# Mixer with MLP, then two modulated differential-attention, convolution and pooling layers

A Trainium2 kernel in Tile, and a series of changes to it. Each change is traced through the code, then its result is given.

Weights arrive as raw tiles on the sync queue. ScalarE and VectorE split them into hi and lo F32R parts, and TensorE sums three products per tile into PSUM banks of tag acc. Side work such as wmod, ctx_norm, modulated and att_chain is written as generators: spawn gives each a rate in steps per tick, wtiles calls tick once per kb, and drain steps each generator it is given to its end. Most large activations share the 26 SBUF slots of tag s4, and gates, keys and values and layer results pass through DRAM tiles. Tile adds the semaphores from the order in which the code is traced, so a generator's write must be traced before the read that uses it.

## The inputs

The reference program's inputs, by name, type and shape:

~~~text
x: float32 [1, 256, 2048]
p: float32 [1, 1, 256, 256]
norm_mix_pre: float32 [1, 2048]
norm_mix_post: float32 [1, 2048]
norm_mlp_pre: float32 [1, 2048]
norm_mlp_post: float32 [1, 2048]
w_in: float32 [1, 2048, 4656]
conv_w: float32 [1, 4, 1024]
conv_b: float32 [1, 1024]
lru_wa: float32 [1, 16, 64, 64]
lru_ba: float32 [1, 16, 64]
lru_wx: float32 [1, 16, 64, 64]
lru_bx: float32 [1, 16, 64]
lru_lambda: float32 [1, 1024]
cmp_pe_k: float32 [1, 32, 64]
cmp_w1_k: float32 [1, 2048, 256]
cmp_w2_k: float32 [1, 256, 64]
cmp_pe_v: float32 [1, 32, 64]
cmp_w1_v: float32 [1, 2048, 256]
cmp_w2_v: float32 [1, 256, 64]
rel_bias: float32 [32, 16]
gnorm_lru: float32 [1, 1024]
gnorm_nsa: float32 [1, 1024]
w_out: float32 [1, 2048, 2048]
mlp_w1: float32 [1, 2048, 8192]
mlp_w2: float32 [1, 8192, 2048]
ple_gate: float32 [1, 2048, 2048]
ple_proj: float32 [1, 256, 2048]
c_2: float32 [1, 2048]
ctx_2: float32 [1, 256, 2048]
c_ctx_2: float32 [2048]
w_mod_2: float32 [2, 2048, 6144]
b_mod_2: float32 [2, 6144]
norm_g_2: float32 [2, 2048]
w_in_2: float32 [2, 2048, 6656]
lambda_q1_2: float32 [2, 64]
lambda_k1_2: float32 [2, 64]
lambda_q2_2: float32 [2, 64]
lambda_k2_2: float32 [2, 64]
subln_g_2: float32 [2, 128]
w_pool_2: float32 [2, 4, 128, 128]
pool_scale_2: float32 [2, 512]
w_dw_2: float32 [2, 31, 512]
b_dw_2: float32 [2, 512]
conv_ln_g_2: float32 [2, 512]
conv_ln_b_2: float32 [2, 512]
w_pw2_2: float32 [2, 512, 512]
w_out_2: float32 [2, 2048, 2048]
final_g_2: float32 [2048]
~~~

## The kernel

This version passes the check below. Parts that the changes do not touch are left out, as marked.

~~~python
import math
from contextlib import ExitStack
import numpy as np
import concourse.bass as bass
from concourse import mybir
from concourse._compat import with_exitstack
F32 = mybir.dt.float32
F32R = mybir.dt.float32r
I32 = mybir.dt.int32
AF = mybir.ActivationFunctionType
OP = mybir.AluOpType
AX = mybir.AxisListType
PSUM = bass.MemoryType.PSUM
DRAM = bass.MemoryType.DRAM
P = 128
D = 2048
EPS = 1e-6
GELU_C = math.sqrt(2.0 / math.pi)
NCMP = 15
LW = 384
POOL_HW = (1, 2, 4, 8)
VCOLS = [
# ... lines 23 to 26 left out
VOFF = {}
# ... lines 28 to 31 left out
NV = _o
class Act:
    def __init__(self, hi, lo):
        self.hi, self.lo = hi, lo
    def st(self, k, m):
        s = slice(m * P, (m + 1) * P)
        return self.hi[k // 4][:, k % 4, s], self.lo[k // 4][:, k % 4, s]
    def mv(self, k):
        return self.hi[k // 4][:, k % 4, :], self.lo[k // 4][:, k % 4, :]
class Kern:
    def __init__(self, tc, ctx, a):
        self.tc, self.nc, self.a = tc, tc.nc, a
        pool = lambda name, **kw: ctx.enter_context(tc.tile_pool(name=name, bufs=1, **kw))
# ... lines 45 to 52 left out
    def nm(self, s):
        self.uid += 1
        return f"{s}_{self.uid}"
    def s4(self, shape, dt=F32, n="s"):
        return self.sp.tile([P] + list(shape), dt, name=self.nm(n), tag="s4", bufs=NS4)
    def t2(self, role, shape=(512,), dt=F32, bufs=2):
        return self.tp.tile([P] + list(shape), dt, name=self.nm(role), tag=role, bufs=bufs)
    def sm(self, n=8, p=P):
        return self.tp.tile([p, n], F32, name=self.nm("sm"), tag=f"sm{n}", bufs=SMB.get(n, 4))
    def bank(self, tag, bufs):
        return self.pp.tile([P, 512], F32, name=self.nm(tag), tag=tag, bufs=bufs)
    def acc(self):
        return self.bank("acc", 3)
    def ms(self):
        return self.bank("ms", 2)
    def spawn(self, gen, rate):
        b = [gen, rate, 0.0]
        self.bg.append(b)
        return b
# ... lines 72 to 77 left out
    def step(self, b):
        if next(b[0], self) is self:
            self.bg.remove(b)
    def drain(self, *bs):
        for b in bs:
            while b in self.bg:
                self.step(b)
    def vec(self, name, i=0, n=1):
        o = VOFF[name] + i
        return self.V[:, o:o + n]
    def mm(self, out, l, r, start, stop):
        return self.nc.tensor.matmul(out, l, r, start=start, stop=stop, skip_group_check=True)
    def tr(self, out, in_):
        return self.nc.tensor.transpose(out, in_, self.ident)
    def act(self, out, in_, f=AF.Copy, **kw):
        return self.nc.scalar.activation(out, in_, f, **kw)
    def tt(self, out, a, b, op):
        return self.nc.vector.tensor_tensor(out, a, b, op)
    def ts(self, out, a, s1, s2, o0, o1=OP.bypass):
        if s2 is None:
            return self.nc.vector.tensor_scalar(out, a, s1, None, o0)
        return self.nc.vector.tensor_scalar(out, a, s1, s2, o0, o1)
    def stt(self, out, a, s, b, o0, o1):
        return self.nc.vector.scalar_tensor_tensor(out, a, s, b, o0, o1)
    def rsqrt(self, out, v, t):
# ... lines 103 to 113 left out
    def rms_r(self, ss, n, width, mul=1.0):
# ... lines 115 to 117 left out
        return r
    def load(self, out, src, eng=None):
        return (eng or self.nc.sync).dma_start(out, src)
    def wtiles(self, src, kbs=None):
        kbs = range(src.shape[0]) if kbs is None else kbs
        for kb in kbs:
            hi, lo = self.split(self.raw(src[kb]))
            for kk in range(2):
                yield kb * 2 + kk, hi[:, kk * 512:(kk + 1) * 512], lo[:, kk * 512:(kk + 1) * 512]
            self.tick()
    def raw(self, src):
        t = self.wp.tile([P, 1024], F32, name=self.nm("raw"), tag="raw", bufs=NRAW)
        t = t[0:src.shape[0], 0:src.shape[1]]
        self.load(t, src)
        return t
    def split(self, raw):
        w = raw.shape[-1]
        hi = self.wp.tile([P, 1024], F32R, name=self.nm("wh"), tag="wh", bufs=NWS)
        lo = self.wp.tile([P, 1024], F32R, name=self.nm("wl"), tag="wl", bufs=NWS)
        self.act(hi[:, :w], raw)
        self.tt(lo[:, :w], raw, hi[:, :w].bitcast(F32), OP.subtract)
        return hi, lo
# ... lines 140 to 148 left out
    def lin2(self, stream, n, x, k0=0):
        pss = [self.acc(), self.acc()]
        for i, (k, wh, wl) in enumerate(stream):
            xh, xl = x.mv(k - k0)
            for ct in range(4):
                o = pss[ct // 2][:, (ct % 2) * 256:(ct % 2 + 1) * 256]
                c = slice(ct * P, (ct + 1) * P)
                first = self.mm(o, wh[:, c], xh, i == 0 and ct % 2 == 0, False)
                if i == 0:
                    if ct % 2 == 0:
                        head = first
                    else:
                        self.after(first, head)
                self.mm(o, wh[:, c], xl, False, False)
                self.mm(o, wl[:, c], xh, False, i == n - 1)
        return pss
    def after(self, later, earlier):
        self.tc.add_manual_dep(
# ... lines 167 to 169 left out
    def place(self, y, i):
        y.hi[i], y.lo[i] = self.s4([4, 256], F32R, "yh"), self.s4([4, 256], F32R, "yl")
    def new_act(self, n):
        return Act([self.s4([4, 256], F32R, "ah") for _ in range(n // 4)],
                   [self.s4([4, 256], F32R, "al") for _ in range(n // 4)])
    def tsplit(self, src, ch, x, k, scale=None, bias=None):
        ps = self.ms()
        for i in range(2):
            for m in range(2):
                self.tr(ps[:, i * 256 + m * P:i * 256 + (m + 1) * P], src(m, ch + i))
        hi, lo = x.hi[k // 4], x.lo[k // 4]
        if scale is None:
            h, l = hi[:, k % 4:k % 4 + 2, :], lo[:, k % 4:k % 4 + 2, :]
            p3 = ps.rearrange("p (c t) -> p c t", c=2)
            self.act(h, p3)
            self.tt(l, p3, h.bitcast(F32), OP.subtract)
            return
        for i in range(2):
            h, l = hi[:, k % 4 + i, :], lo[:, k % 4 + i, :]
            s = ps[:, i * 256:(i + 1) * 256]
            if bias is None:
                self.act(h, s, AF.Identity, scale=scale(ch + i))
                self.stt(l, s, scale(ch + i), h.bitcast(F32), OP.mult, OP.subtract)
            else:
                v = self.t2("tcc", [256])
                self.ts(v, s, scale(ch + i), bias(ch + i), OP.mult, OP.add)
                self.act(h, v)
                self.tt(l, v, h.bitcast(F32), OP.subtract)
    def vsplit(self, h, l, v):
        self.act(h, v)
        self.tt(l, v, h.bitcast(F32), OP.subtract)
    def bcast_row(self, src, c):
        t = self.t2("bc")
        self.load(t, src[c * 512:(c + 1) * 512].partition_broadcast(P))
# ... lines 204 to 207 left out
    def keep(self, n):
        self.kept += n
        return self.K[:, self.kept - n:self.kept]
    def setup(self):
        nc, a = self.nc, self.a
        self.K, self.kept = self.cp.tile([P, 48], F32, name="kept"), 0
        c = lambda shape, n, dt=F32: self.cp.tile(shape, dt, name=n)
# ... lines 215 to 228 left out
    def setup_mod(self):
        self.AB = [self.cp.tile([P, 2, 2, 16], F32, name=f"ab{l}") for l in range(2)]
        self.gates = [self.dp.tile([2, D], F32, name=f"gate{l}") for l in range(2)]
        self.sT = self.cp.tile([P, 16, 32], F32, name="sT")
        self.nc.gpsimd.memset(self.sT, 0.0)
        for r, n in enumerate(("c", "c_ctx")):
            v = self.vec(n, 0, 16)
            th = self.sm(16)
            self.act(th, v, AF.Tanh, scale=0.5)
            self.stt(th, th, 1.0, v, OP.add, OP.mult)
            self.ts(self.sT[:, :, r], th, 0.5, None, OP.mult)
        self.sel = self.cp.tile([P, 2, 32], F32, name="sel")
        self.nc.gpsimd.memset(self.sel, 0.0)
        for r in range(2):
            self.nc.gpsimd.memset(self.sel[:, r, r:r + 1], 1.0)
    def setup2(self):
        a = self.a
        self.load(self.cos, a["cos"])
        self.load(self.sin, a["sin"])
        self.load(self.pcorr, a["pcorr"])
        self.lamt, self.subln = [], []
        for l in range(2):
            li = 0.8 - 0.6 * math.exp(-0.3 * l)
            lv = self.t2("B", [4, 64])
            self.load(lv, a["lambdas"][l].partition_broadcast(P))
            lq = self.t2("D", [2, 64])
            self.tt(lq, lv[:, 0:2, :], lv[:, 2:4, :], OP.mult)
            ls = self.sm(2)
            self.nc.vector.tensor_reduce(ls, lq, AX.X, OP.add)
            le = self.sm(2)
            self.act(le, ls, AF.Exp)
            lt = self.keep(1)
            self.tt(lt, le[:, 0:1], le[:, 1:2], OP.subtract)
            self.ts(lt, lt, li, None, OP.add)
            self.lamt.append(lt)
            sb = self.cp.tile([P, P], F32, name=f"subln{l}")
            self.load(sb, a["subln"][l].partition_broadcast(P))
            self.ts(sb, sb, 0.5 * (1.0 - li), None, OP.mult)
            self.subln.append(sb)
    def wmod_tiles(self, l, parts):
        def load(part, hf, k):
            c0 = part * 2048 + hf * 1024
            w = self.wp.tile([P, 1024], F32, name=self.nm("wmt"), tag="wmod", bufs=NWM)
            self.load(w, self.a["w_mod"][l, k * P:(k + 1) * P, c0:c0 + 1024])
            return w
# ... lines 274 to 278 left out
    def b_mod(self, l, part, hf):
        bt = self.wp.tile([P, 1024], F32, name=self.nm("wmb"), tag="wmod", bufs=NWM)[0:1]
# ... lines 281 to 283 left out
    def wmod(self, l, parts, by_vector, ns=2):
        tiles = self.wmod_tiles(l, parts)
        for part in parts:
            ps = None if by_vector else self.bank("wm", 1)
            for hf in range(2):
                acc = [self.s4([1024], n="wacc") for _ in range(ns)] if by_vector else None
                for k in range(16):
                    w = next(tiles)
                    yield
                    if not by_vector:
                        self.wmm(ps, hf, self.sT[:, k, :], w, k == 0, False)
                        continue
                    for r in range(ns):
                        s = self.sT[:, k, r:r + 1]
                        if k == 0:
                            i = self.ts(acc[r], w, s, None, OP.mult)
                        else:
                            i = self.stt(acc[r], w, s, acc[r], OP.mult, OP.add)
                        self.tc.keep_in_program_order(i)
                bt = self.b_mod(l, part, hf)
                yield
                if by_vector:
                    ps = ps or self.bank("wm", 1)
                    for r in range(ns):
                        self.wmm(ps, hf, self.sel[:, r, :], acc[r], r == 0, False)
                for r in range(ns):
                    self.wmm(ps, hf, self.sel[0:1, r, :], bt, False, r == ns - 1)
            yield
            self.wmod_out(l, part, ps)
            yield
        for r in range(2 if 1 in parts else 0):
            A = self.AB[l][:, 0, r, :]
            self.stt(A, A, 1.0, self.vec("norm_g", 16 * l, 16), OP.add, OP.mult)
    def wmod_out(self, l, part, ps):
        sb = self.t2("wsb", bufs=1)
        self.act(sb, ps)
        if part == 2:
            for r in range(2):
                self.load(self.gates[l][r].rearrange("(h q n) -> q h n", h=2, q=4),
                          sb[r:r + 97:32, :].rearrange("q (h n) -> q h n", h=2))
            return
        pt = self.bank("wm", 1)
        for b in range(4):
            self.tr(pt[:, b * P:(b + 1) * P], sb[:, b * P:(b + 1) * P])
        p6 = pt.rearrange("p (h b q r) -> p r h q b", h=2, b=2, q=4)
        for r in range(2):
            for h in range(2):
                o = self.AB[l][:, 1 - part, r, h * 8:h * 8 + 8].rearrange("p (q b) -> p q b", q=4)
                self.nc.vector.tensor_copy(o, p6[:, r, h])
    def wmods(self):
        while self.mod0 in self.bg:
            yield
        yield from self.wmod(1, (0, 1), True)
        yield from self.wmod(0, (2,), True)
    def wmm(self, ps, hf, l, r, start, stop):
        for q in range(4):
            self.nc.tensor.matmul(ps[32 * q:32 * q + 32, hf * 256:(hf + 1) * 256], l, r[:, q * 256:(q + 1) * 256],
                                  start=start, stop=stop, skip_group_check=True, tile_position=(0, 32 * q))
    def bias_tables(self):
        a, nc = self.a, self.nc
        self.load(self.vmask, a["vmask"])
        self.load(self.anyc, a["anyc"])
        rb = self.t2("rb", [16], bufs=1)
        self.load(rb[0:32, :], a["rel_bias"])
        nc.gpsimd.memset(rb[32:33, :], 1.0)
        oh = self.s4([LW + 512], n="oh")
        self.load(oh[0:33, :], a["onehot"])
        yield
        ps = self.ms()
        self.mm(ps[0:16, 0:LW], rb[0:33, :], oh[0:33, 0:LW], True, True)
        sb = self.t2("D", [LW])
        self.act(sb[0:16, :], ps[0:16, 0:LW])
        yield
        ps = self.ms()
        for b in range(4):
            self.mm(ps[:, b * 16:(b + 1) * 16], oh[0:33, LW + b * P:LW + (b + 1) * P], rb[0:33, :], True, True)
        sd = self.t2("sc", [4, 16])
        self.act(sd, ps[:, 0:64].rearrange("p (b h) -> p b h", b=4))
        yield
        td = self.dp.tile([4, P, 16], F32, name="bias_t")
        self.load(td.rearrange("b p h -> p b h"), sd, nc.gpsimd)
        td = td.rearrange("b p h -> (b p) h")
        self.cb = self.cp.tile([P, 2, NCMP, 16], F32, name="cb")
        for m in range(2):
            for n in range(NCMP):
                d0 = 255 + m * P - 16 * n - 31
                self.load(self.cb[:, m, n, :], td[d0:d0 + P, :], nc.gpsimd)
        self.bias_d = self.dp.tile([16, P, LW], F32, name="bias_d")
        for h in range(0, 16, 4):
            self.load(self.bias_d[h:h + 4], sb[h:h + 4, None, :].to_broadcast([4, P, LW]))
            yield
    def gelu2(self, x, sq, t):
        self.act(sq, x, AF.Square)
        self.ts(sq, sq, 0.044715, 1.0, OP.mult, OP.add)
        self.tt(sq, sq, x, OP.mult)
        self.act(t, sq, AF.Tanh, scale=GELU_C)
        self.stt(t, t, 1.0, x, OP.add, OP.mult)
    def compress(self, kcv, which):
        nc = self.nc
        S = self.s4([4, 256], n="kcs")
# ... lines 384 to 397 left out
        for kb in range(4):
            raw = self.raw(self.a[f"cmp_w1_{which}"][kb])
            yield
            for cc in range(4):
                c, h = kb * 4 + cc, cc % 2
                nc.tensor.matmul(hps[64 * h:64 * h + 60, 0:256], blk[:, c, :], raw[:, cc * 256:(cc + 1) * 256],
                                 start=c < 2, stop=c > 13, skip_group_check=True, tile_position=(0, 64 * h))
        hsb, sel = self.t2("xc", [256]), self.t2("tb", [60])
        nc.vector.memset(hsb, 0.0)
# ... lines 407 to 418 left out
    def first_front(self):
# ... lines 420 to 422 left out
        for i in range(4):
            self.load(xT[i], a["xT"][:, 4 * i:4 * i + 4, :])
            for j in range(4):
                k = 4 * i + j
                h, l = aT.hi[i][:, j, :], aT.lo[i][:, j, :]
                g = self.vec("g_mix_pre", k)
                self.act(h, xT[i][:, j, :], AF.Identity, scale=g)
                self.stt(l, xT[i][:, j, :], g, h.bitcast(F32), OP.mult, OP.subtract)
    def first_norm(self):
        nc = self.nc
        sa = self.s4([2, 256], n="sa")
        for i in range(4):
            sq = self.s4([4, 256], n="sq")
            self.act(sq, self.xT[i], AF.Square)
            for j in (0, 2):
                if i == j == 0:
# ... lines 439 to 443 left out
        for m in range(2):
            for j in range(2):
                self.mm(ps[:, m:m + 1], sa[:, j, m * P:(m + 1) * P], self.ones[:, 0:1], j == 0, j == 1)
        s2 = self.sm(2)
        nc.vector.tensor_copy(s2, ps[:, 0:2])
        r0 = self.rms_r(s2, 2, D)
# ... lines 450 to 454 left out
    def spread_r0(self):
        ps = self.ms()
        for m in range(2):
            dg = self.t2("B", [P])
            self.ts(dg, self.ident, self.r0[:, m:m + 1], None, OP.mult)
            self.mm(ps[:, m * P:(m + 1) * P], self.ones, dg, True, True)
        self.r0bc = self.cp.tile([P, 256], F32, name="r0bc")
        self.act(self.r0bc, ps[:, 0:256])
# ... lines 463 to 466 left out
    def mixers(self):
        nc, a, aT = self.nc, self.a, self.aT
        w_in = a["w_in"]
        def dup(ps):
            return ps.rearrange("p (g d) -> p g d", g=4)[:, :, None, :].to_broadcast([P, 4, 2, 64])
        nrm = self.spawn(self.first_norm(), 1.3)
        pss = self.lin_pair(w_in[6])
        self.drain(nrm)
        r0 = self.r0
        kcd, vcd = self.s4([2, 4, 2, 64], n="kcd"), self.s4([2, 4, 2, 64], n="vcd")
        for m in range(2):
            self.act(kcd[:, m], dup(pss[m][:, 0:256]), AF.Identity, scale=r0[:, m:m + 1])
            self.act(vcd[:, m], dup(pss[m][:, 256:512]), AF.Identity, scale=r0[:, m:m + 1])
        self.lru_consts()
        self.kd, self.vv = [], self.s4([2, 2, 256], n="vv")
        cmp = self.spawn(self.compression(kcd, vcd), CMP_RATE)
        tab = self.spawn(self.bias_tables(), 0.4)
        for br in range(2):
            pss = self.lin_pair(w_in[7 + br])
            t = self.s4([2, 4, 2, 64], n="kd")
            for m in range(2):
                self.act(t[:, m], dup(pss[m][:, 0:256]), AF.Identity, scale=r0[:, m:m + 1])
                self.act(self.vv[:, br, m], pss[m][:, 256:512], AF.Identity, scale=r0[:, m:m + 1])
            self.kd.append(t)
        self.mod0 = self.spawn(self.wmod(0, (0, 1), False), WMOD_RATE)
        self.spread_r0()
        ps = self.acc()
        hi, lo = self.split(self.raw(a["w_gates"]))
        for k in range(16):
            c = slice(k * 48, (k + 1) * 48)
            xh, xl = aT.mv(k)
            self.mm3(ps[0:48, 0:256], hi[:, c], lo[:, c], xh, xl, k == 0, k == 15)
        gc = self.t2("B", [256])[0:48]
        self.tt(gc, ps[0:48, 0:256], self.r0bc[0:48], OP.mult)
        self.act(gc, gc, AF.Tanh, scale=0.5)
        self.drain(tab)
        self.qs = []
        for grp in range(2):
            pss = self.lin_pair(w_in[4 + grp])
            if grp == 0:
                self.drain(cmp)
                ps = self.ms()
                for m in range(2):
                    self.nc.tensor.transpose(ps[:, m * 48:(m + 1) * 48], gc[:, m * P:(m + 1) * P], self.ident[0:48, 0:48])
                self.gt = self.cp.tile([P, 2, 16, 3], F32, name="gt")
                self.ts(self.gt.rearrange("p m h b -> p (m h b)"), ps[:, 0:96], 0.5, 0.5, OP.mult, OP.add)
            t = self.s4([2, 512], n="q")
            for m in range(2):
                self.act(t[:, m], pss[m], AF.Identity, scale=self.r0q[:, m:m + 1])
            self.qs.append(t)
            if grp == 0:
                nsa = self.spawn(self.nsa(), NSA_RATE)
        self.cn = self.spawn(self.ctx_norm(), CTX_RATE)
        hs, jobs = [], []
        for grp in range(2):
# ... lines 522 to 527 left out
            hs.append(u)
            jobs.append(self.spawn(self.recur(grp, u, A4, Q4), LRU_RATE))
        self.yl = self.new_act(8)
        ssa = self.t2("wsb", [256], bufs=1)
        for grp in range(2):
            pss = self.lin2(self.wtiles(w_in[2 + grp]), 16, aT)
            self.drain(jobs[grp])
            for j in range(2):
                gx, sq, t = self.t2("A", [2, 256]), self.t2("B", [2, 256]), self.t2("D", [2, 256])
                self.tt(gx, pss[j].rearrange("p (c t) -> p c t", c=2), self.r0bc[:, None, :].to_broadcast([P, 2, 256]), OP.mult)
                self.gelu2(gx, sq, t)
                self.tt(t, t, hs[grp][:, 2 * j:2 * j + 2, :], OP.mult)
                self.act(sq, t, AF.Square)
                for i in range(2):
                    ct = grp * 4 + j * 2 + i
# ... lines 543 to 547 left out
                    g = self.vec("gn_lru", ct)
                    self.act(h, t[:, i, :], AF.Identity, scale=g)
                    self.stt(l, t[:, i, :], g, h.bitcast(F32), OP.mult, OP.subtract)
        self.drain(nsa)
        ps = self.ms()
        for m in range(2):
            self.mm(ps[:, m:m + 1], ssa[:, m * P:(m + 1) * P], self.ones[:, 0:1], True, True)
        s2 = self.sm(2)
        nc.vector.tensor_copy(s2, ps[:, 0:2])
        r1 = self.rms_r(s2, 2, 1024, 0.25)
        self.r1 = self.keep(2)
        self.ts(self.r1, r1, 0.5, None, OP.mult)
    def compression(self, kcd, vcd):
        nc, a = self.nc, self.a
        hk = yield from self.compress(kcd, "k")
        w2 = self.t2("w2", [2, 2, 64])
        self.load(w2, a["cmp_w2_k"])
# ... lines 565 to 567 left out
        self.kcT = kcT = self.cp.tile([P, 4, 2, NCMP], F32, name="kcT")
# ... lines 569 to 666 left out
    def nsa_scores(self, g, m, pr, qT, kT, bias, o):
# ... lines 668 to 686 left out
        return res
    def nsa_out(self, g, m, r, e, sums, o):
        nk = P * (m + 1)
        ps = self.bank("pt", 1)
# ... lines 691 to 768 left out
    def toks(self, n):
        return [[self.s4([1024], n=n) for _ in range(2)] for _ in range(2)]
    def load_toks(self, src, n):
        t = self.toks(n)
        for m in range(2):
# ... lines 774 to 776 left out
    def store_toks(self, dst, t):
        for m in range(2):
            for hf in range(2):
                self.load(dst[m * P:(m + 1) * P, hf * 1024:(hf + 1) * 1024], t[m][hf])
# ... lines 781 to 784 left out
    def chunk(self, t, m, c):
        return t[m][c // 2][:, (c % 2) * 512:(c % 2 + 1) * 512]
    def first_out(self):
        a = self.a
        h = self.toks("h")
        y = self.toks("y")
        ss = self.sm(8)
        for c in range(4):
            p2 = [self.acc(), self.acc()]
            self.lin1(self.wtiles(a["w_out"][c], range(4, 8)), 8, self.yn, p2, 8)
            p1 = [self.acc(), self.acc()]
            self.lin1(self.wtiles(a["w_out"][c], range(0, 4)), 8, self.yl, p1)
            for m in range(2):
                self.load(self.chunk(h, m, c), a["x"][m * P:(m + 1) * P, c * 512:(c + 1) * 512])
            gc = self.bcast_row(a["norm_mix_post"], c)
            for m in range(2):
                yc = self.chunk(y, m, c)
                self.act(yc, p2[m], AF.Identity, scale=self.r2[:, m:m + 1])
                self.stt(yc, p1[m], self.r1[:, m:m + 1], yc, OP.mult, OP.add)
                self.sumsq(ss[:, 4 * m + c:4 * m + c + 1], yc)
                self.tt(yc, yc, gc, OP.mult)
        r = self.rms_r(self.ss4(ss), 2, D)
        self.add_norm(h, y, r)
        return h
    def tok_src(self, h):
        return lambda m, ch: h[m][ch // 8][:, (ch % 8) * P:(ch % 8 + 1) * P]
    def mlp(self, h, late):
        nc, a = self.nc, self.a
        x = self.new_act(16)
# ... lines 814 to 825 left out
        for q in range(4):
            hid = self.new_act(0)
            for g in range(4):
# ... lines 829 to 831 left out
                for j in range(2):
# ... lines 833 to 835 left out
                    self.act(rl, pss[j].rearrange("p (c t) -> p c t", c=2), AF.Relu)
                    self.act(v, rl, AF.Square)
                    self.vsplit(hh, hl, v)
            if q == 3:
                late()
            for c in range(4):
                pss = [self.acc(), self.acc()]
                self.lin1(self.wtiles(a["mlp_w2"][c], range(8 * q, 8 * q + 8)), 16, hid, pss, 16 * q)
                gc = self.bcast_row(a["norm_mlp_post"], c) if q == 3 else None
                for m in range(2):
# ... lines 846 to 850 left out
                    if q == 3:
                        self.sumsq(fs[:, 4 * m + c:4 * m + c + 1], fc)
                        self.tt(fc, fc, gc, OP.mult)
        t = self.sm(2)
        self.tt(t, self.ss4(fs), rm2, OP.mult)
        self.tt(t, t, rm2, OP.mult)
# ... lines 857 to 859 left out
    def ple_proj(self):
        a = self.a
        self.pj = self.dp.tile([4, 2, P, 512], F32, name="pj")
        pT = self.s4([2, 256], n="pT")
        self.load(pT, a["pT"])
        pa = Act([self.s4([2, 256], F32R, "ph")], [self.s4([2, 256], F32R, "pl")])
        self.vsplit(pa.hi[0], pa.lo[0], pT)
        for c in range(4):
            hi, lo = self.split(self.raw(a["ple_proj"][c]))
            pj = [self.acc(), self.acc()]
            self.lin1([(k, hi[:, k * 512:(k + 1) * 512], lo[:, k * 512:(k + 1) * 512]) for k in range(2)], 2, pa, pj)
            for m in range(2):
                t = self.t2("E")
                self.act(t, pj[m], scale=0.5)
                self.load(self.pj[c, m], t)
# ... lines 875 to 878 left out
    def ple(self, h, x):
        a = self.a
        ss = self.sm(8)
        for c in range(4):
            pe = [self.t2("B") for _ in range(2)]
            for m in range(2):
                self.load(pe[m], self.pj[c, m])
            pg = [self.acc(), self.acc()]
            self.lin1(self.wtiles(a["ple_gate"][c]), 16, x, pg)
            for m in range(2):
                hc = self.chunk(h, m, c)
                th = self.t2("D")
                self.act(th, pg[m], AF.Tanh, scale=0.5)
                self.stt(th, th, 1.0, pe[m], OP.add, OP.mult)
                self.tt(hc, hc, th, OP.add)
                self.sumsq(ss[:, 4 * m + c:4 * m + c + 1], hc)
        return self.ss4(ss)
    def modulated(self, src, ss, AB, r, o):
        rr = self.rms_r(ss, 2, D)
        for c in range(4):
            xn = self.s4([2, 512], n="xn")
            for m in range(2):
                self.load(xn[:, m], src[m * P:(m + 1) * P, c * 512:(c + 1) * 512], self.nc.gpsimd)
                self.act(xn[:, m], xn[:, m], AF.Identity, scale=rr[:, m:m + 1])
            for k in range(0, 4, 2):
                self.tsplit(lambda m, ch: xn[:, m, (ch % 4) * P:(ch % 4 + 1) * P], 4 * c + k, o, 4 * c + k,
                            scale=lambda ch: AB[:, 0, r, ch:ch + 1], bias=lambda ch: AB[:, 1, r, ch:ch + 1])
                yield
    def lin_tok(self, w, x, out):
        pss = [self.acc(), self.acc()]
        self.lin1(self.wtiles(w), 16, x, pss)
        for m in range(2):
            self.act(out[:, m], pss[m])
    def lin_rope(self, w, x, out):
        pss = [self.acc(), self.acc()]
        self.lin1(self.wtiles(w), 16, x, pss)
        for m in range(2):
            self.act(out[:, m], pss[m])
        for m in range(2):
            t, t2 = self.t2("E", [8, 64]), self.t2("D", [8, 2, 2, 16])
            self.tt(t, out[:, m].rearrange("p (h d) -> p h d", h=8), self.cos[:, m][:, None, :].to_broadcast([P, 8, 64]), OP.mult)
            p5 = out[:, m].rearrange("p (h a f e) -> p h a f e", h=8, a=2, f=2)
            for f in range(2):
                self.tt(t2[:, :, :, f, :], p5[:, :, :, 1 - f, :],
                        self.sin[:, m, :, f, :][:, None, :, :].to_broadcast([P, 8, 2, 16]), OP.mult)
            self.tt(out[:, m], t.rearrange("p h d -> p (h d)"), t2.rearrange("p h a f e -> p (h a f e)"), OP.add)
    def silu2(self, ps, out):
        th = self.t2("D", ps.shape[1:])
        self.act(th, ps, AF.Tanh, scale=0.5)
        self.stt(out, th, 1.0, ps, OP.add, OP.mult)
    def att_streams(self, l, grp, x, kvc, rope):
        w = self.a["w_in_2"][l]
# ... lines 931 to 948 left out
        G = self.s4([2, 4, P], n="G")
# ... lines 950 to 952 left out
    def att_chain(self, l, grp, y, q, ks, vs, G):
# ... lines 954 to 956 left out
        nt = 2 * len(ks)
        nk = nt * P
        o = self.s4([8, P], n="o")
        ss = self.sm(8)
        late = None
        for pq in range(2):
            qT = self.s4([2, 2, 256], F32R, "qT")
# ... lines 964 to 970 left out
            for i in range(2):
                hd = 2 * pq + i
                kT = self.s4([2, 512], F32R, "kT")
                ps = self.ms()
                for t in range(nt):
                    self.tr(ps[:, t * P:(t + 1) * P], ks[t // 2][:, t % 2, hd * P:(hd + 1) * P])
                self.vsplit(kT[:, 0, 0:nk], kT[:, 1, 0:nk], ps[:, 0:nk])
                yield
                for m in range(2):
                    nxt = self.att_scores(l, m, hd, nk, qT[:, :, i, m * P:(m + 1) * P], kT)
                    if late is not None:
                        yield
                        self.att_out(late, nt, vs, o, ss)
                    late = nxt
                    yield
        self.att_out(late, nt, vs, o, ss)
        yield
        r = self.rms_r(ss, 8, P)
# ... lines 989 to 993 left out
        self.place(y, grp)
        for kk in range(0, 4, 2):
            self.tsplit(lambda m, ch: o[:, m * 4 + ch, :], kk, y, 4 * grp + kk)
            yield
    def att_scores(self, l, m, hd, nk, qT, kT):
        nc = self.nc
        mx, sums = self.sm(2), self.sm(2)
        es = []
        pss = [self.ms(), self.ms()]
        for i, (qi, ki) in enumerate(((0, 0), (0, 1), (1, 0))):
            for c in range(2):
                b = slice(c * 64, c * 64 + 64)
                self.mm(pss[c][:, 0:nk], qT[b, qi], kT[b, ki, 0:nk], i == 0, i == 2)
        for c in range(2):
            ps = pss[c]
            nc.vector.tensor_reduce(mx[:, c:c + 1], ps[:, 0:nk], AX.X, OP.max)
            nm = self.sm(1)
            self.ts(nm, mx[:, c:c + 1], -0.125, None, OP.mult)
            e = self.t2("AB"[c])
            self.act(e[:, 0:nk], ps[:, 0:nk], AF.Exp, bias=nm, scale=0.125, accum_out=sums[:, c:c + 1])
            es.append(e)
        rs, q = self.sm(2), self.sm(1)
        nc.vector.reciprocal(rs, sums)
        self.ts(q, sums[:, 0:1], rs[:, 1:2], self.lamt[l], OP.mult, OP.mult)
        self.stt(es[0][:, 0:nk], es[1][:, 0:nk], q, es[0][:, 0:nk], OP.mult, OP.subtract)
        self.ts(rs[:, 0:1], rs[:, 0:1], -1.0, None, OP.mult)
        return m, hd, es[0], rs[:, 0:1]
    def att_out(self, late, nt, vs, o, ss):
        m, hd, p, rs = late
        nk = nt * P
        ps = self.bank("pt", 1)
        for t in range(nt):
            self.tr(ps[:, t * P:(t + 1) * P], p[:, t * P:(t + 1) * P])
        pT = self.t2("C")
        self.act(pT[:, 0:nk], ps[:, 0:nk])
        po = self.bank("av", 1)
        for t in range(nt):
            self.mm(po[:, 0:P], pT[:, t * P:(t + 1) * P], vs[t // 2][:, t % 2, hd * P:(hd + 1) * P], t == 0, t == nt - 1)
        self.act(o[:, m * 4 + hd, :], po[:, 0:P], AF.Identity, scale=rs)
        j = self.t2("tcc", [P])
        self.act(j, po[:, 0:P], AF.Square, scale=rs, accum_out=ss[:, m * 4 + hd:m * 4 + hd + 1])
    def conv_streams(self, l, x):
        w = self.a["w_in_2"][l]
        pss = self.lin2(self.wtiles(w[10]), 16, x)
        u = self.s4([4, 256], n="u")
        for j in range(2):
            self.act(u[:, 2 * j:2 * j + 2, :], pss[j].rearrange("p (c t) -> p c t", c=2))
        pss = self.lin2(self.wtiles(w[11]), 16, x)
        for j in range(2):
            th = self.t2("D", [2, 256])
            self.act(th, pss[j].rearrange("p (c t) -> p c t", c=2), AF.Tanh, scale=0.5)
            self.stt(u[:, 2 * j:2 * j + 2, :], th, 1.0, u[:, 2 * j:2 * j + 2, :], OP.add, OP.mult)
        return u
    def conv_chain(self, l, u, y, s):
        for ct in range(4):
            wd = lambda k: self.vec("w_dw", (l * 31 + k) * 4 + ct)
            self.ts(y[:, ct, :], u[:, ct, :], wd(15), None, OP.mult)
            for k in range(31):
                d = k - 15
                if d == 0:
                    continue
                t0, t1 = max(0, -d), min(256, 256 - d)
                i = self.stt(y[:, ct, t0:t1], u[:, ct, t0 + d:t1 + d], wd(k), y[:, ct, t0:t1], OP.mult, OP.add)
                self.tc.keep_in_program_order(i)
                if k % 2 == 1:
# ... lines 1059 to 1064 left out
        for ct in range(4):
            self.stt(y[:, ct, :], ps[:, 0:256], -1.0 / 512.0, y[:, ct, :], OP.mult, OP.add)
        yield
        sq = u
        self.act(sq, y, AF.Square)
        ps = self.bank("av", 1)
        for ct in range(4):
# ... lines 1072 to 1077 left out
        for ct in range(4):
# ... lines 1079 to 1081 left out
            self.act(th, z, AF.Tanh, scale=0.5)
            self.stt(th, th, 1.0, z, OP.add, OP.mult)
            self.vsplit(s.hi[0][:, ct, :], s.lo[0][:, ct, :], th)
            yield
# ... lines 1086 to 1091 left out
    def pool_chain(self, l, u4, yp):
# ... lines 1093 to 1095 left out
        for g in range(4):
            hw = POOL_HW[g]
            u, s = self.t2("xc", [272]), self.t2("ta", [272])
            nc.gpsimd.memset(u[:, 0:8], 0.0)
            nc.gpsimd.memset(u[:, 264:272], 0.0)
            self.act(u[:, 8:264], u4[:, g, :])
            n, src = 1, u
            while n <= hw:
                wd = 272 - 2 * n + 1
                self.tt(s[:, 0:wd], src[:, 0:wd], src[:, n:n + wd], OP.add)
                src, n = s, 2 * n
            o = 8 - hw
# ... lines 1108 to 1128 left out
    def layer(self, l, x, kvc, rope, conv=None):
        a = self.a
        w = a["w_in_2"][l]
        y = Act([None] * 4, [None] * 4)
        cy, s, conv = conv or self.conv(l, self.conv_streams(l, x))
        at = self.att_streams(l, 0, x, kvc, rope)
        att0 = self.spawn(self.att_chain(l, 0, y, *at), ATT_RATE)
        at = self.att_streams(l, 1, x, kvc, rope)
        self.drain(att0)
        att1 = self.spawn(self.att_chain(l, 1, y, *at), ATT_RATE)
        u = self.pool_streams(l, x)
        yp = self.s4([4, 256], n="yp")
        pool = self.spawn(self.pool_chain(l, u, yp), 1.0)
        self.gated(w[9], x, y, 8, yp, 0.5, pool)
        self.drain(conv)
        pss = self.lin2(self.wtiles(a["w_pw2"][l]), 4, s)
        for j in range(2):
            self.act(cy[:, 2 * j:2 * j + 2, :], pss[j].rearrange("p (c t) -> p c t", c=2), scale=0.25)
        self.gated(w[12], x, y, 12, cy, 1.0, conv)
        self.drain(att1)
        return y
    def layer_out(self, l, y, gate, r, res):
        a = self.a
        xo = self.load_toks(res, "xo")
        ss = self.sm(8)
        for c in range(4):
            pss = [self.acc(), self.acc()]
            self.lin1(self.wtiles(a["w_out_2"][l][c]), 16, y, pss)
            gb = self.bcast_row(gate[r], c)
            for m in range(2):
                self.out_chunk(pss[m], gb, xo, ss, m, c)
        return xo, self.ss4(ss)
# ... lines 1161 to 1166 left out
    def last_out(self, l, y, gate, res, out):
        a = self.a
        xo = self.load_toks(res, "xo")
        ss = self.sm(8)
        for c in range(4):
            gb = self.bcast_row(gate, c)
# ... lines 1173 to 1179 left out
            for m in range(2):
# ... lines 1181 to 1187 left out
                if c == 3:
                    s1 = self.sm(1)
                    self.nc.vector.tensor_reduce(s1, ss[:, 4 * m:4 * m + 4], AX.X, OP.add)
                    rr = self.rms_r(s1, 1, D)
                    for i in range(4):
                        xi = self.chunk(xo, m, i)
                        if i % 2:
                            self.act(xi, xi, AF.Identity, scale=rr)
                        else:
                            self.ts(xi, xi, rr, None, OP.mult)
                        self.load(out[m * P:(m + 1) * P, i * 512:(i + 1) * 512], xi)
    def wkept(self, src):
        for kb in range(8):
            raw = self.raw(src[kb])
            if kb < 6:
                hi, lo = (self.s4([1024], F32R, n) for n in ("kh", "kl"))
# ... lines 1204 to 1206 left out
            for kk in range(2):
                yield kb * 2 + kk, hi[:, kk * 512:(kk + 1) * 512], lo[:, kk * 512:(kk + 1) * 512]
    def ctx_norm(self):
        ss = self.sm(4)
        for m in range(2):
            for hf in range(2):
                t = self.s4([1024], n="ctx")
                self.load(t, self.a["ctx"][m * P:(m + 1) * P, hf * 1024:(hf + 1) * 1024])
                yield
                self.act(t, t, AF.Square, accum_out=ss[:, 2 * m + hf:2 * m + hf + 1])
        self.cr = self.keep(2)
        self.tt(self.cr, ss[:, 0:4:2], ss[:, 1:4:2], OP.add)
    def ctx_kv(self, l, x):
        w = self.a["w_in_2"][l]
        for grp in range(2):
            for i in range(2):
                t = self.s4([2, 512], n="kv")
                self.lin_tok(w[2 + 2 * i + grp], x, t)
                self.load(self.kvd[l][grp][i], t)
    def run(self, out):
        a = self.a
        dt = lambda n, shape: self.dp.tile(shape, F32, name=n)
        self.kvd = [[[dt(f"kvd{l}{g}{i}", [P, 2, 512]) for i in range(2)] for g in range(2)] for l in range(2)]
        x_d = [dt(f"x_d{l}", [256, D]) for l in range(2)]
        ctx_d = dt("ctx_d", [256, D])
        self.setup()
        self.first_front()
        self.setup_mod()
        self.mixers()
        self.setup2()
        self.mod0[1] = WMOD_RATE1
        h = self.first_out()
        self.drain(self.cn)
        self.ple_proj()
        self.mod0[1] = WMOD_RATE2
        mod1 = self.spawn(self.wmods(), WMODV_RATE)
        ca = []
        def late():
            self.drain(self.mod0, mod1)
            ca.append(self.new_act(16))
            ca.append(self.spawn(self.modulated(a["ctx"], self.cr, self.AB[0], 1, ca[0]), 0.3))
        self.mlp(h, late)
        ca, cm = ca
        self.drain(cm)
        px = self.new_act(16)
        pi = self.spawn(self.ple_in(h, px), 1.0)
        u = self.conv_streams(0, ca)
        self.drain(pi)
        conv = self.conv(0, u)
        ss = self.ple(h, px)
        self.store_toks(x_d[0], h)
        xs = self.keep(2)
        self.nc.vector.tensor_copy(xs, ss)
        y = self.layer(0, ca, None, False, conv)
        xa = self.new_act(16)
        xm = self.spawn(self.modulated(x_d[0], xs, self.AB[0], 0, xa), 0.5)
        xo, css = self.layer_out(0, y, self.gates[0], 1, a["ctx"])
        self.drain(xm)
        self.store_toks(ctx_d, xo)
        self.nc.vector.tensor_copy(self.cr, css)
        y = self.layer(0, xa, self.kvd[0], True)
        ca = self.new_act(16)
        cm = self.spawn(self.modulated(ctx_d, self.cr, self.AB[1], 1, ca), 0.5)
        xo, ss = self.layer_out(0, y, self.gates[0], 0, x_d[0])
        self.store_toks(x_d[1], xo)
        self.drain(cm)
        xa = self.new_act(16)
        xm = self.spawn(self.modulated(x_d[1], ss, self.AB[1], 0, xa), 1.0)
        self.spawn(self.wmod(1, (2,), True, 1), WMODG_RATE)
        self.ctx_kv(1, ca)
        self.drain(xm)
        y = self.layer(1, xa, self.kvd[1], True)
        self.last_out(1, y, self.gates[1][0], x_d[1], out)
WARM = 24
CMP_RATE = 0.5
NSA_RATE = 2.3
LRU_RATE = 1.2
WMOD_RATE = 1.0
WMOD_RATE1 = 0.7
CTX_RATE = 0.2
WMODV_RATE = 0.5
WMOD_RATE2 = 0.6
WMODG_RATE = 0.35
CONV_RATE = 0.9
ATT_RATE = 1.0
NS4 = 26
NRAW = 5
NWS = 3
NWM = 2
SMB = {1: 6, 2: 10, 4: 6, 8: 8, 16: 2}
@with_exitstack
def tile_kernel(ctx: ExitStack, tc, out, a):
    Kern(tc, ctx, a).run(out)
def _chan(v):
    v = np.asarray(v)
    return v.reshape(-1, P).T
def _groups(w):
    k, n = w.shape
    return np.ascontiguousarray(w.reshape(k // 256, 2, P, n // 512, 512).transpose(3, 0, 2, 1, 4)).reshape(
        n // 512, k // 256, P, 1024)
def _bucket(dist):
    n = np.maximum(dist, 0)
    nf = np.maximum(n, 1).astype(np.float32)
    big = 16 + (np.log(nf / np.float32(16)) / np.float32(math.log(128 / 16)) * np.float32(16)).astype(np.int32)
    return np.where(n < 16, n, np.minimum(big, 31))
def _onehot(dist):
# ... lines 1313 to 1391 left out
def kernel(**inputs):
# ... lines 1393 to 1397 left out
    for name, v in _layout(inputs).items():
        v = np.ascontiguousarray(v)
        arrays[f"in_{name}_dram"] = v
        args[name] = nc.dram_tensor(f"in_{name}_dram", v.shape, mybir.dt.from_np(v.dtype), kind="ExternalInput").ap()
    out = nc.dram_tensor("out_dram", (256, D), F32, kind="ExternalOutput").ap()
# ... lines 1403 to 1407 left out
~~~

## The check

Each version is built for the chip and then run in the instruction-level simulator with its race detector on. The run must end, and the outputs must be finite and agree with the reference within bounds. A version can fail by a data race (a PSUM bank conflict among them), a semaphore race, a deadlock, NaN or inf, wrong values, a read of memory that it has not written, or a refusal by the build. The simulator fills memory that was never written with NaN and refuses most reads of bytes that still belong to an earlier tile. Tile gives a tile its slot at its first write; tiles of one tag take their slots in the order in which the code first writes them, while other ready work may be reordered; a deadlock over slots is found when the kernel is built.

## Change 1, to the kernel above

~~~diff
--- before.py
+++ after.py
@@ -898,7 +898,7 @@
         for c in range(4):
             xn = self.s4([2, 512], n="xn")
             for m in range(2):
-                self.load(xn[:, m], src[m * P:(m + 1) * P, c * 512:(c + 1) * 512], self.nc.gpsimd)
+                self.load(xn[:, m], src[m * P:(m + 1) * P, c * 512:(c + 1) * 512])
                 self.act(xn[:, m], xn[:, m], AF.Identity, scale=rr[:, m:m + 1])
             for k in range(0, 4, 2):
                 self.tsplit(lambda m, ch: xn[:, m, (ch % 4) * P:(ch % 4 + 1) * P], 4 * c + k, o, 4 * c + k,
@@ -1012,14 +1012,14 @@
             e = self.t2("AB"[c])
             self.act(e[:, 0:nk], ps[:, 0:nk], AF.Exp, bias=nm, scale=0.125, accum_out=sums[:, c:c + 1])
             es.append(e)
-        rs, q = self.sm(2), self.sm(1)
+        rs = self.sm(2)
         nc.vector.reciprocal(rs, sums)
-        self.ts(q, sums[:, 0:1], rs[:, 1:2], self.lamt[l], OP.mult, OP.mult)
-        self.stt(es[0][:, 0:nk], es[1][:, 0:nk], q, es[0][:, 0:nk], OP.mult, OP.subtract)
-        self.ts(rs[:, 0:1], rs[:, 0:1], -1.0, None, OP.mult)
-        return m, hd, es[0], rs[:, 0:1]
+        self.tt(rs[:, 1:2], rs[:, 1:2], self.lamt[l], OP.mult)
+        self.ts(es[1][:, 0:nk], es[1][:, 0:nk], rs[:, 1:2], None, OP.mult)
+        self.stt(es[0][:, 0:nk], es[0][:, 0:nk], rs[:, 0:1], es[1][:, 0:nk], OP.mult, OP.subtract)
+        return m, hd, es[0]
     def att_out(self, late, nt, vs, o, ss):
-        m, hd, p, rs = late
+        m, hd, p = late
         nk = nt * P
         ps = self.bank("pt", 1)
         for t in range(nt):
@@ -1029,9 +1029,9 @@
         po = self.bank("av", 1)
         for t in range(nt):
             self.mm(po[:, 0:P], pT[:, t * P:(t + 1) * P], vs[t // 2][:, t % 2, hd * P:(hd + 1) * P], t == 0, t == nt - 1)
-        self.act(o[:, m * 4 + hd, :], po[:, 0:P], AF.Identity, scale=rs)
+        self.act(o[:, m * 4 + hd, :], po[:, 0:P])
         j = self.t2("tcc", [P])
-        self.act(j, po[:, 0:P], AF.Square, scale=rs, accum_out=ss[:, m * 4 + hd:m * 4 + hd + 1])
+        self.act(j, po[:, 0:P], AF.Square, accum_out=ss[:, m * 4 + hd:m * 4 + hd + 1])
     def conv_streams(self, l, x):
         w = self.a["w_in_2"][l]
         pss = self.lin2(self.wtiles(w[10]), 16, x)
@@ -1282,13 +1282,13 @@
 NSA_RATE = 2.3
 LRU_RATE = 1.2
 WMOD_RATE = 1.0
-WMOD_RATE1 = 0.7
+WMOD_RATE1 = 0.8
 CTX_RATE = 0.2
 WMODV_RATE = 0.5
 WMOD_RATE2 = 0.6
-WMODG_RATE = 0.35
+WMODG_RATE = 0.25
 CONV_RATE = 0.9
-ATT_RATE = 1.0
+ATT_RATE = 1.1
 NS4 = 26
 NRAW = 5
 NWS = 3
~~~

The change moves the xn loads of modulated to the sync queue, normalises the attention probabilities inside att_scores instead of scaling in att_out, and alters WMOD_RATE1, WMODG_RATE and ATT_RATE. Two things are to be checked: whether the rewritten att_scores and att_out give o and ss the same values as before, and whether the background wmod writes gates[1] before last_out reads it.

`att_scores` now makes `rs[:, 1:2]` lam / sums1, multiplies `es[1]` by it, and writes `es[0]` / sums0 minus that. The kernel above wrote `es[1]` * lam * sums0 / sums1 minus `es[0]` and scaled `po` by -1 / sums0, which is the same expression after the product with V. `o` and `ss` keep their values.

`gates[1]` is written only by `wmod_out`, in the generator spawned by `self.spawn(self.wmod(1, (2,), True, 1), WMODG_RATE)`. The handle is dropped, so no `drain` names it and only ticks advance it. Each half yields 16 + 1 times and one more yield follows both, so `wmod_out` runs in step 36. At 0.25 steps per tick that takes 144 ticks.

`wtiles` ticks once per kb, eight times for 16 k tiles. `ctx_kv` gives 4 x 8 = 32. `layer` streams the groups `w[0]` to `w[12]`, the first nine in the shortened `att_streams` and `pool_streams`, 13 x 8 = 104, and `w_pw2` adds 2. These 138 ticks give 34 steps. Then `gb = self.bcast_row(gate, c)` with c = 0 loads a gate row that was never written.

Verdict: it produces NaN or inf.

Result: the version produced NaN or inf.

~~~text
NonfiniteError: gate1_170 has 65536 nan elements, 100%
~~~

## Change 2, to the kernel above

~~~diff
--- before.py
+++ after.py
@@ -898,7 +898,7 @@
         for c in range(4):
             xn = self.s4([2, 512], n="xn")
             for m in range(2):
-                self.load(xn[:, m], src[m * P:(m + 1) * P, c * 512:(c + 1) * 512], self.nc.gpsimd)
+                self.load(xn[:, m], src[m * P:(m + 1) * P, c * 512:(c + 1) * 512])
                 self.act(xn[:, m], xn[:, m], AF.Identity, scale=rr[:, m:m + 1])
             for k in range(0, 4, 2):
                 self.tsplit(lambda m, ch: xn[:, m, (ch % 4) * P:(ch % 4 + 1) * P], 4 * c + k, o, 4 * c + k,
@@ -1012,14 +1012,14 @@
             e = self.t2("AB"[c])
             self.act(e[:, 0:nk], ps[:, 0:nk], AF.Exp, bias=nm, scale=0.125, accum_out=sums[:, c:c + 1])
             es.append(e)
-        rs, q = self.sm(2), self.sm(1)
+        rs = self.sm(2)
         nc.vector.reciprocal(rs, sums)
-        self.ts(q, sums[:, 0:1], rs[:, 1:2], self.lamt[l], OP.mult, OP.mult)
-        self.stt(es[0][:, 0:nk], es[1][:, 0:nk], q, es[0][:, 0:nk], OP.mult, OP.subtract)
-        self.ts(rs[:, 0:1], rs[:, 0:1], -1.0, None, OP.mult)
-        return m, hd, es[0], rs[:, 0:1]
+        self.tt(rs[:, 1:2], rs[:, 1:2], self.lamt[l], OP.mult)
+        self.ts(es[1][:, 0:nk], es[1][:, 0:nk], rs[:, 1:2], None, OP.mult)
+        self.stt(es[0][:, 0:nk], es[0][:, 0:nk], rs[:, 0:1], es[1][:, 0:nk], OP.mult, OP.subtract)
+        return m, hd, es[0]
     def att_out(self, late, nt, vs, o, ss):
-        m, hd, p, rs = late
+        m, hd, p = late
         nk = nt * P
         ps = self.bank("pt", 1)
         for t in range(nt):
@@ -1029,9 +1029,9 @@
         po = self.bank("av", 1)
         for t in range(nt):
             self.mm(po[:, 0:P], pT[:, t * P:(t + 1) * P], vs[t // 2][:, t % 2, hd * P:(hd + 1) * P], t == 0, t == nt - 1)
-        self.act(o[:, m * 4 + hd, :], po[:, 0:P], AF.Identity, scale=rs)
+        self.act(o[:, m * 4 + hd, :], po[:, 0:P])
         j = self.t2("tcc", [P])
-        self.act(j, po[:, 0:P], AF.Square, scale=rs, accum_out=ss[:, m * 4 + hd:m * 4 + hd + 1])
+        self.act(j, po[:, 0:P], AF.Square, accum_out=ss[:, m * 4 + hd:m * 4 + hd + 1])
     def conv_streams(self, l, x):
         w = self.a["w_in_2"][l]
         pss = self.lin2(self.wtiles(w[10]), 16, x)
@@ -1282,7 +1282,7 @@
 NSA_RATE = 2.3
 LRU_RATE = 1.2
 WMOD_RATE = 1.0
-WMOD_RATE1 = 0.7
+WMOD_RATE1 = 0.8
 CTX_RATE = 0.2
 WMODV_RATE = 0.5
 WMOD_RATE2 = 0.6
~~~

The change issues the xn loads of modulated from the sync queue, applies both softmax normalisers inside att_scores so that att_out copies po unscaled, and raises WMOD_RATE1. Two things are to be checked: whether the xn loads obtain their s4 slots without blocking sync loads on which those slots depend, and whether es[0] leaves att_scores with the sign and scale that att_out needs.

`modulated` writes one `xn` tile per c, and the transposes in its two `tsplit` calls are the last readers. Slots follow the order of first writes in the code, which the queue does not alter. Its source is an input or was stored earlier in the code, so an `xn` load could wait for good only if its slot had to come from a tile whose last use depends on that load or on work behind it, such as s4 tiles first written after it. `NS4` is 26. Beside `layer_out` live y 8, xo 4, the new Act 8 and `xn` 1, so 21. Beside `ctx_kv` live ca 8, xa 8, `xn` 1 and up to 4 kv and wacc tiles, again 21. After `late()` live h 4, the sum behind `fc` 4, hid 8, ca 8 and `xn` 1, so 25, with mod1 drained. A slot is always left.

`reciprocal` gives 1 / sums. `es[1]` becomes e1 * lam / sums1, and `stt` computes e0 / sums0 minus that, with a positive sign. `po` is therefore the finished head output, and both activations read this same `po`. `WMOD_RATE1` only paces mod0, which `late` drains before `AB[0]` is read.

Verdict: it passes the check.

Result: the version passed the check.

## Change 3, to the kernel above

~~~diff
--- before.py
+++ after.py
@@ -1029,9 +1029,9 @@
         po = self.bank("av", 1)
         for t in range(nt):
             self.mm(po[:, 0:P], pT[:, t * P:(t + 1) * P], vs[t // 2][:, t % 2, hd * P:(hd + 1) * P], t == 0, t == nt - 1)
-        self.act(o[:, m * 4 + hd, :], po[:, 0:P], AF.Identity, scale=rs)
+        self.act(o[:, m * 4 + hd, :], po[:, 0:P])
         j = self.t2("tcc", [P])
-        self.act(j, po[:, 0:P], AF.Square, scale=rs, accum_out=ss[:, m * 4 + hd:m * 4 + hd + 1])
+        self.act(j, po[:, 0:P], AF.Square, accum_out=ss[:, m * 4 + hd:m * 4 + hd + 1])
     def conv_streams(self, l, x):
         w = self.a["w_in_2"][l]
         pss = self.lin2(self.wtiles(w[10]), 16, x)
~~~

The change removes scale=rs from the two activations in att_out, so that o and ss are formed from po as it stands, while att_scores is unchanged. Two things are to be checked: whether the sums of squares in ss give an r that matches the unscaled o, and whether o keeps the sign and relative scale that the rest of att_chain needs.

`ss` gets its columns from `AF.Square` of `po` with `accum_out`, and `o` is a copy of the same `po`. Each column `m * 4 + hd` belongs to one head and one token half, and `r = self.rms_r(ss, 8, P)` normalises each column over its 128 elements. A positive factor common to a row of one head is therefore divided out again, up to `EPS`, and `r` matches the unscaled `o`.

`att_scores` still ends with `self.stt(es[0][:, 0:nk], es[1][:, 0:nk], q, es[0][:, 0:nk], OP.mult, OP.subtract)`, where q is sums0 * lam / sums1. The tile returned is e1 * q - e0, which is -sums0 times the wanted e0 / sums0 - lam * e1 / sums1. The factor -1 / sums0 sits in `rs[:, 0:1]`, made by `self.ts(rs[:, 0:1], rs[:, 0:1], -1.0, None, OP.mult)`, and after the change `att_out` unpacks `rs` but uses it nowhere.

The size sums0 falls out through `r`. The sign does not: squares do not carry it, and an inverse root mean square is positive. Every head of both groups enters `y` negated, eight of the 16 k tiles that the output product sums, in every call of `layer`.

Verdict: it gives wrong values.

Result: the version gave wrong values.

~~~text
output 0 (1, 256, 2048): relative error 1.034e+00 (under 2e-2 is asked for); farthest at (0, 246, 1829): -3.6642489433288574 for 6.950769424438477
~~~
